# A change to a kernel

A Trainium2 kernel in raw Bass. Each change is traced through the code before it is run; then its result is given, and at the end why.

## The inputs

From the reference program:

~~~python
D_MODEL = 1024
BATCH = 1
SEQ = 512
DEPTH = 1
MIX_WIDTH = D_MODEL
MLSTM_WIDTH = D_MODEL // 2
MLSTM_HEADS = 4
MLSTM_HEAD_DIM = MLSTM_WIDTH // MLSTM_HEADS
CHUNK = 64
CONV_WIDTH = 4
POOL_WIDTH = MIX_WIDTH - MLSTM_WIDTH
POOL_WINDOWS = (2, 4, 8, 16)
POOL_GROUP = POOL_WIDTH // len(POOL_WINDOWS)
N_IN = 4 * MLSTM_WIDTH + 2 * MLSTM_HEADS + POOL_WIDTH
MEM_LEN = 256
XATTN_HEADS = 4
XATTN_HEAD_DIM = D_MODEL // XATTN_HEADS
N_EXPERTS = 16
N_GROUPS = 4
EXPERTS_PER_GROUP = N_EXPERTS // N_GROUPS
TOP_K = 2
D_EXPERT = D_MODEL // 4
MOE_BLOCK = 128
DEEPNORM_ALPHA = (2 * DEPTH) ** 0.25
DEEPNORM_BETA = (8 * DEPTH) ** -0.25
LN_EPS = 1e-5
GRID_W = 64
CTX_LEN = 256
N_MIXERS = 3
HY_ORDER = 2
HY_FILTER_WIDTH = 64
HY_EMB_DIM = 33
HY_INNER_MLPS = 2
HY_DECAY_TARGET = 1e-2
HY_SHORT_DECAY_PCT = 0.3
HY_LONG_DECAY_PCT = 1.5
RW_HEAD_DIM = 64
RW_HEADS = D_MODEL // RW_HEAD_DIM
RW_DECAY_LORA = max(32, int(round(1.8 * D_MODEL ** 0.5 / 32)) * 32)
RW_GN_EPS = 64e-5
def setup_inputs(seed=0):
    out = dict(first_inputs(seed))
    for name, value in second_inputs(seed + 1).items():
        if name != "x":
            out[name + "_2"] = value
    return out
def setup_inputs(seed=0):
    import zlib
    import numpy as np
    out = dict(_drawn_inputs(seed))
    spreads = {}
    factors = {'b_i': 64.0,
     'head_norm_g': 4.231,
     'router_bias': 2.877,
     'ln_moe_b': 2.857,
     'hy_b_in_2': 3.639,
     'hy_conv_b_2': 3.456,
     'hy_f_b1_2': 2.795,
     'hy_f_freq_2': 8.0,
     'hy_b_out_2': 3.732,
     'pool_scale': 3.311}
    for name, (base, spread) in spreads.items():
        noise = np.random.default_rng([zlib.crc32(name.encode()), seed]).standard_normal(out[name].shape)
        drawn = base * np.exp(spread * noise) if base else spread * noise
        out[name] = __import__('jax').numpy.asarray(drawn.astype(out[name].dtype))
    for name, factor in factors.items():
        out[name] = (out[name] * factor).astype(out[name].dtype)
    return out
~~~

## The kernel

This version passes the check below. Parts that the changes do not touch are left out, as marked.

~~~python
from contextlib import ExitStack
import numpy as np
import concourse.bass as bass
from concourse import mybir
P = 128
D = 1024
KD = D // P
S = 512
ST = S // P
MEM = 256
HEADS = 4
DH = 128
XDH = 256
NE = 16
# ... lines 15 to 20 left out
CAP = 64
# ... lines 22 to 26 left out
UNIT = 2048
COLS = UNIT // KD
# ... lines 29 to 40 left out
AX = mybir.AxisListType.X
# ... lines 42 to 53 left out
MOD_EARLY = 16
# ... lines 55 to 132 left out
class Count:
    def __init__(self, sem):
        self.sem, self.n, self.i, self.per, self.first = sem, 0, None, 0, 0
    def at(self, more=0):
        v = self.n + more
        return v if self.i is None else v + self.i * self.per
    def inc(self, ins, by=1):
        ins.then_inc(self.sem, by)
        self.n += by
# ... lines 142 to 148 left out
        self.psum, self.banks = psum, banks
        self.filled, self.emptied = Count(filled), Count(emptied)
    def bank(self, more=0):
        return self.psum[:, self.banks[(self.filled.n + more) % len(self.banks)], :]
def build(nc, ins, out):
    with ExitStack() as ctx:
        def sb(name, shape):
            return ctx.enter_context(nc.sbuf_tensor(name, shape, F32))
        def sem(name):
            return ctx.enter_context(nc.semaphore(name))
# ... lines 159 to 161 left out
        def part(name, shape):
            return ctx.enter_context(nc.sbuf_tensor(name, shape, F32R))
# ... lines 164 to 167 left out
        arena = under("arena", [P, 6, KD * S])
        arena_low = [part(f"arena_low{r}", [P, KD * S]) for r in range(6)]
        psum = ctx.enter_context(nc.psum_tensor("psum", [P, 8, 512], F32))
        ones = sb("ones", [P, P])
# ... lines 172 to 199 left out
        acol = sb("acol", [P, 2, ST, HEADS])
# ... lines 201 to 206 left out
        def head_stat(h, n):
            return route[:, 5, 16 * h + 4 * n:16 * h + 4 * n + 4]
        def vcol(name, j):
            return vec[:, VAT[name] + j:VAT[name] + j + 1]
        def region(r, at=0, tiles=KD, width=S):
            return arena[:, r, at:at + tiles * width].rearrange("p (k n) -> p k n", k=tiles)
        def low_region(r, at=0, tiles=KD, width=S):
            return arena_low[r][:, at:at + tiles * width].rearrange("p (k n) -> p k n", k=tiles)
        mod_in = [arena[:, 5, UNIT * b:UNIT * b + UNIT].rearrange("p (k n) -> p k n", k=KD) for b in range(2)]
        mod_in.append(ring[:, RING, :].rearrange("p (k n) -> p k n", k=KD))
        mod_in += [arena[:, 2, UNIT * b:UNIT * b + UNIT].rearrange("p (k n) -> p k n", k=KD) for b in range(2)]
        mod_sum = [scratch[:, 0, 0:COLS], scratch[:, 0, COLS:2 * COLS], arena[:, 4, 3840:4096],
                   route[:, 1:5, :].rearrange("p a n -> p (a n)")]
        def modulation_slot(u):
            return u % 3 if u < MOD_EARLY else 2 + (u - MOD_EARLY) % 3
        def modulation_use(u):
            return u // 3 + 1 if u < MOD_EARLY else (6 if (u - MOD_EARLY) % 3 == 0 else 1) + (u - MOD_EARLY) // 3
        def summed_at(u):
            return scratch[:, 1, COLS:2 * COLS] if u % MOD_SUMS == 2 and u > MOD_EARLY else mod_sum[u % MOD_SUMS]
# ... lines 226 to 232 left out
        arg = arena[:, 4, 0:512]
        zfeat, fw1 = arena[0:EMB, 4, 1024:1536], arena[0:EMB, 4, 768:896]
        fw2 = arena[0:HW, 4, 512:768].rearrange("p (n m) -> p n m", n=2)
        k_out = ring[:, RING1, :].rearrange("p (a j n) -> p a j n", a=2, j=4)
        fw3 = ring[:, RING1 + 1, :]
        window = [ring[:, RING1 + 2, 1024 * b:1024 * b + 1024].rearrange("p (k n) -> p k n", k=ST) for b in range(2)]
        x = region(0)
# ... lines 240 to 246 stand in the diff
        rows = [arena[0:HEADS, 4, 1584 + 512 * n:2096 + 512 * n] for n in range(4)]
        mixed = region(5)
        decays = [region(2, 2048 * b, ST) for b in range(2)]
        centred = [region(4, 512 * b, ST, P) for b in range(2)]
        squares = region(4, 1024, ST, P)
# ... lines 252 to 263 left out
        x_blk = [arena[:, 4, D * r:D * r + D] for r in range(2)]
# ... lines 265 to 267 left out
        y_blk = [arena[:, 5, 6 * FE + D * r:6 * FE + D * r + D] for r in range(2)]
# ... lines 269 to 305 left out
        moe2_slot = [ring[:, n, :] for n in range(WHOLE)] + [arena[:, 1, UNIT * b:UNIT * b + UNIT] for b in range(2)]
        moe2_slot += [arena[:, 2, UNIT:2 * UNIT], arena[:, 3, UNIT:2 * UNIT]]
        aff_t = arena[0:NE, 4, 2560:3072]
        work_t = arena[0:NE, 4, 3072:3584]
        mask_t = arena[0:NE, 4, 3584:4096]
# ... lines 311 to 321 left out
        s_ma, s_ea = sem("act_filled"), sem("act_emptied")
# ... lines 323 to 326 left out
        s_const = sem("pool_consts")
# ... lines 328 to 337 left out
        s_step = sem("dve_step")
# ... lines 339 to 355 left out
        s_row = sem("rows_ready")
        s_largest = sem("largest_filled")
        s_score = sem("scores_filled")
# ... lines 359 to 366 stand in the diff
        s_hn = sem("head_scaled")
        s_turn = sem("head_turned")
        s_ho = sem("head_out")
# ... lines 370 to 419 left out
        note = {}
        block = ctx.enter_context(nc.Block())
        @block.sync
        def _(sp):
# ... lines 424 to 434 left out
                sp.dma_start(dst, src).then_inc(arrived[slot_], 16)
                used.n += 1
                turn[0] += 1
# ... lines 438 to 444 stand in the diff
                    .then_inc(s_min[b], 16)
            half = UNIT // 2
            sp.dma_start(x[:, 0:2, :], ins["x"][:, 0:2, :]).then_inc(s_x[0], 16)
# ... lines 448 to 453 left out
            small = [(vec[:], ins["vecs"]), (wgate_in, ins["wgate"]), (gbias[:], ins["gbias"]),
                     (poolw, ins["poolw"]), (pool16[:], ins["pool16"]),
                     (router[:], ins["router"]), (rbias[:], ins["rbias"].broadcast_to([P, NE])),
                     (lower[:], ins["lower"][:, 0:EPG, 0:EPG].broadcast_to([P, EPG, EPG]))]
# ... lines 458 to 470 left out
            for u in range(RING, 14):
                for n in range(2 * (u - RING) + 3, 2 * (u - RING) + 5):
                    if n <= MOD_EARLY:
                        modulation_in(n)
                load(ins["stream"][BASE["in"] + u])
            for u in range(MOD_EARLY + 1, MOD_EARLY + 3):
                modulation_in(u)
            sp.wait_ge(s_ho, HEADS)
            sp.dma_start(mem_t, ins["mem"]).then_inc(s_mem, 16)
            for u in range(16):
                load(ins["stream"][BASE["xkv"] + u])
                if u == 0:
                    for n in range(MOD_EARLY + 3, MOD_EARLY + 6):
                        modulation_in(n)
                if u in (2, 3):
                    modulation_in(MOD_EARLY + 4 + u)
# ... lines 487 to 578 left out
        def _(pool):
            pool.memset(ones[:], 1.0).then_inc(s_const, 1)
            pool.memset(mean_w[:], 1.0 / D).then_inc(s_const, 1)
            pool.memset(ident[:], 0.0).then_inc(s_const, 1)
            pool.memset(wgate[:], 0.0).then_inc(s_wpad, 1)
            pool.memset(tiny[:], 0.0).then_inc(s_const, 1)
            pool.memset(slot[:], -1.0).then_inc(s_const, 1)
            pool.memset(aff[:], 0.0).then_inc(s_const, 1)
            pool.memset(zero[:], 0.0).then_inc(s_const, 1)
            pool.wait_ge(s_const, 7)
            pool.affine_select(out=ident[:], in_=ident[:], compare_op=ALU.not_equal, fill=1.0, base=0,
# ... lines 590 to 595 stand in the diff
                pool.tensor_tensor(w[:, 0:4], w[:, 0:4], w[:, 4:8], ALU.add).then_inc(s_mstep, 1)
                pool.wait_ge(s_mstep, 2 * u + 1)
                pool.tensor_tensor(w[:, 0:2], w[:, 0:2], w[:, 2:4], ALU.add).then_inc(s_mstep, 1)
                pool.wait_ge(s_mstep, 2 * u + 2)
# ... lines 600 to 606 left out
            for u in range(MOD_EARLY):
                modulation(u)
            for h in range(HEADS):
                for n, j in enumerate(KEYS):
                    pool.wait_ge(s_exp, ST * h + n + 1)
                    blk = decays[h % 2][:, j, P * j:P * j + P]
                    pool.affine_select(out=blk, in_=blk, compare_op=ALU.is_ge, fill=0.0, base=0,
                                       pattern=[[1, P]], channel_multiplier=-1).then_inc(s_tri, 1)
            for u in range(MOD_EARLY, 24):
                modulation(u)
            pool.affine_select(out=tri[:], in_=ones[:], compare_op=ALU.is_ge, fill=0.0, base=0,
                               pattern=[[1, P]], channel_multiplier=-1).then_inc(s_const, 1)
            pool.iota(first64[:], pattern=[[CAP, NE]], base=0, channel_multiplier=0,
                      allow_small_or_imprecise_dtypes=True).then_inc(s_const, 1)
            pool.iota(steps64[:], pattern=[[CAP, 8]], base=CAP, channel_multiplier=0,
                      allow_small_or_imprecise_dtypes=True).then_inc(s_const, 1)
            pool.iota(token_no[:], pattern=[[P, ST]], base=0, channel_multiplier=1,
                      allow_small_or_imprecise_dtypes=True).then_inc(s_const, 1)
# ... lines 625 to 654 left out
            for t in range(ST - 1):
                at = slice(P * t, P * t + P)
                if t < 2:
                    pool.wait_ge(s_ea, ROWS_BACK + 2 * t + 2)
# ... lines 659 to 672 left out
        def _(pe):
# ... lines 674 to 679 left out
            def begin(b):
                if b.filled.i is not None or b.filled.n >= len(b.banks):
                    pe.wait_ge(b.emptied.sem, b.filled.at(1 - len(b.banks)))
                return b.bank()
            def mm(o, lhs, rhs, start, stop, ends=None, tr=False):
                if tr:
                    ins_ = pe.transpose(o, lhs, rhs)
                else:
                    ins_ = pe.matmul(o, lhs, rhs, start=start, stop=stop)
                if ends is not None:
                    ends.filled.inc(ins_)
                elif owed:
                    ins_.then_inc(owed.pop(0), 1)
                return ins_
            def begin_next(b):
                if b.filled.n + 1 >= len(b.banks):
                    pe.wait_ge(b.emptied.sem, b.filled.at(2 - len(b.banks)))
                return b.bank(1)
            def read(b, ago=0):
                pe.wait_ge(b.emptied.sem, b.filled.at(-ago))
# ... lines 700 to 806 left out
            def layer_norm(src, sq, ready, means=token_means):
# ... lines 808 to 812 left out
                along_rows(ln_stat[:, 1, :], lambda: pe.wait_ge(s_rstd, HEADS + ln_no[0]), 6)
            def modulation(first, b=bk_a):
                o = begin(b)
                for u in range(first, first + 2):
                    pe.wait_ge(s_mod, u + 1)
                    for j in range(2):
                        ins_ = mm(o[:, 2 * (u - first) + j:2 * (u - first) + j + 1],
                                  summed_at(u)[:, P * j:P * j + P], ones[:, 0:1], True, True)
                    if u == first:
                        ins_.then_inc(s_msum, 1)
                mm(o[:, 4:5], ident[:], ones[:, 0:1], True, True).then_inc(s_msum, 1)
                mm(o[:, 4:5], ident[:], ones[:, 0:1], True, True, b)
            pe.wait_ge(s_const, 9)
# ... lines 826 to 854 left out
            note["u"] = bk_a.filled.n
# ... lines 856 to 866 left out
            for n in range(2):
                for t in range(ST):
                    at = HEADS * (ST * n + t)
                    mm(o[:, at:at + HEADS], rows[3 * n][:, P * t:P * t + P], ident[0:HEADS, 0:HEADS],
# ... lines 871 to 876 left out
            score_of = [psum[:, 0, :], psum[:, 1, P:S], psum[:, 3, 2 * P:S], psum[:, 1, 0:P]]
            def largest(h):
                if h:
                    pe.wait_ge(s_exp, ST * h)
                pick = ident[0:HEADS, h:h + 1].broadcast_to([HEADS, P])
                mm(psum[:, 2, :], pick, rows[2], True, True).then_inc(s_largest, 1)
            def scores(h):
                for n, j in enumerate(KEYS):
                    if h:
# ... lines 886 to 907 stand in the diff
                    pe.wait_ge(s_ho, h)
# ... lines 909 to 914 stand in the diff
                if h + 1 < HEADS:
                    largest(h + 1)
                    scores(h + 1)
# ... lines 918 to 920 left out
            bk_m = Banks(psum, [0, 1, 2, 3], s_mix, s_mixe)
            mix_w = [split_unit() for _ in range(2)]
            mix_o = [bk_m.bank(n) for n in range(4)]
            for last in range(2):
                for n in range(4):
                    for i, k in enumerate(MIXERS):
# ... lines 927 to 931 left out
                        at = COLS * k + P * (n % 2)
                        product(mix_o[n], [w_[:, at:at + P] for w_ in mix_w[n // 2]],
                                [f_high[:, k, :], mixed_low[:, k, :]], i == 0, i == KD - 1, bk_m)
                    if not last and n == 0:
# ... lines 936 to 943 stand in the diff
            project(2, f_high, mixed_low, bk_d, then=lambda u: modulation(MOD_EARLY + 2 + 2 * u, bk_d))
            def mixed_in(k):
                if k < 4:
# ... lines 947 to 949 left out
            def after_values(u):
                if u == 0:
                    pe.wait_ge(s_rstd, HEADS + ln_no[0])
# ... lines 953 to 964 left out
            note["scores"] = bk_d.filled.n
# ... lines 966 to 972 left out
            for h in range(HEADS):
                if h + 1 < HEADS:
# ... lines 975 to 984 left out
                note["o_x", h] = bk_a.filled.n
# ... lines 986 to 1001 left out
                           b if last else None)
            router_logits(0, x, lambda k: pe.wait_ge(s_lno, KD + k + 1), bk_a)
            note["router"] = bk_a.filled.n
# ... lines 1005 to 1011 stand in the diff
                for t2 in range(t):
                    mm(o[:, NE * t:NE * t + NE], ones[:], chosen[:, t2, :], t2 == 0, False)
                mm(o[:, NE * t:NE * t + NE], tri[:], chosen[:, t, :], t == 0, True)
            for t in range(ST):
                mm(o[:, NE * ST:NE * ST + NE], ones[:], chosen[:, t, :], t == 0, t == ST - 1,
# ... lines 1017 to 1026 left out
            def block_turned(p):
# ... lines 1028 to 1037 left out
                note["x_blk", p] = bk_d.filled.n
            def up(p):
                o = begin(bk_d)
                pe.wait_ge(s_ed, note["x_blk", p])
# ... lines 1042 to 1051 left out
                note["up", p] = bk_d.filled.n
            def hidden_turned(p):
# ... lines 1054 to 1059 left out
                note["hid_t", p] = bk_a.filled.n
            def down(p):
                w = [unit() for _ in range(experts_of(p))]
                pe.wait_ge(s_ea, note["hid_t", p])
# ... lines 1064 to 1252 left out
            with pe.Fori(0, NE // 2) as i:
# ... lines 1254 to 1284 left out
                pe.wait_ge(s_ea, bk_a.filled.at(-2))
# ... lines 1286 to 1306 left out
        def _(act):
            bk = Banks(psum, [0, 1, 2, 3], s_ma, s_ea)
# ... lines 1309 to 1311 left out
            def take():
                act.wait_ge(s_ma, bk.filled.at(1))
# ... lines 1314 to 1316 left out
            def empty(o, dst, func=ACT.Identity, **more):
                bk.emptied.inc(act.activation(dst, o, func, **more))
# ... lines 1319 to 1333 left out
            def layer_norm(cen, sq, gain, shift, dst, parted=False, then=lambda k: None):
                for k in range(KD):
                    act.wait_ge(s_lnc, KD * ln_no[0] + k + 1)
                    act.activation(sq[:, k, :], cen[:, k, :], ACT.Square).then_inc(s_lnq, 1)
# ... lines 1338 to 1356 left out
            def modulation(first):
                empty(take()[:, 0:4], modc[:, 2 * first:2 * first + 4])
            def modulation_products(u):
                b = modulation_slot(u)
                act.wait_ge(s_min[b], 16 * modulation_use(u))
                for k in range(KD):
                    ins_ = act.activation(mod_in[b][:, k], mod_in[b][:, k], ACT.Copy, scale=csil[:, k:k + 1])
                    if k == KD - 1:
                        ins_.then_inc(s_mprod, 1)
            act.wait_ge(s_const, 9)
# ... lines 1367 to 1377 left out
            high_parts.inc(act.activation(w_high[0][:, half:UNIT], ring[:, 0, half:UNIT], ACT.Copy))
# ... lines 1379 to 1388 left out
            def gate_rows():
                act.wait_ge(s_gb, 1)
                step.inc(act.activation(rows[2], rows[2], ACT.Exp, scale=-1.0))
# ... lines 1392 to 1398 left out
            for n in range(KD):
                act.wait_ge(s_ed, note["qk"] + n + (1 if n < 2 else 2))
# ... lines 1401 to 1403 left out
                if n in (5, 7):
                    modulation(n - 5)
                if n == 1:
                    gate_rows()
# ... lines 1408 to 1417 stand in the diff
                modulation_products(8 + 2 * u)
                modulation_products(9 + 2 * u)
            for h in range(HEADS):
                empty(take(), o_gate[:, h, :], ACT.Sigmoid)
# ... lines 1422 to 1429 left out
            for g in range(4):
                if g:
                    act.wait_ge(s_pool, g)
                empty(take(), u_pad[:, 16:528])
# ... lines 1434 to 1437 left out
            for g in range(4):
                o = take()
                high(f_high[:, 4 + g, :], o, ACT.Identity, scale=vcol("pool_scale", g))
                empty(o, mixed[:, 4 + g, :], scale=vcol("pool_scale", g))
            o = take()
            empty(o[:, 0:2 * ST * HEADS], acol[:].rearrange("p a t h -> p (a t h)"))
            note["acol"] = bk.emptied.at()
            act.wait_ge(s_ea, bk.emptied.at())
# ... lines 1446 to 1452 stand in the diff
            exps(0)
            split()
# ... lines 1455 to 1463 stand in the diff
                    act.wait_ge(s_ho, h)
                    high(f_high[:, h - 1, :], mixed[:, h - 1, :])
            act.wait_ge(s_ho, HEADS)
            high(f_high[:, HEADS - 1, :], mixed[:, HEADS - 1, :])
            split(2)
            modulation_products(MOD_EARLY)
            modulation_products(MOD_EARLY + 1)
# ... lines 1471 to 1473 left out
            modulation_products(MOD_EARLY + 2)
            modulation_products(MOD_EARLY + 3)
            split(2)
            modulation_products(MOD_EARLY + 4)
            modulation_products(MOD_EARLY + 5)
            split()
            def values(u):
                for m in range(2):
                    o = take()
                    empty(o[:, 0:COLS], v_x[:, m, COLS * u:COLS * u + COLS])
# ... lines 1484 to 1488 left out
            for n in range(KD):
                o = take()
                empty(o[:, 0:MEM], k_x[:, n, :])
                if n % 2 == 1:
                    split()
                if n in (3, 5):
                    modulation_products(MOD_EARLY + 6 + (n - 3) // 2)
# ... lines 1496 to 1502 left out
            for n in range(KD):
                empty(take(), q_x[:, n, :])
                if n % 2 == 1:
                    split()
            def exps_x(h):
                p_exp = p_exps[h % 2]
                for t in range(ST):
                    act.wait_ge(s_ed, note["scores"] + ST * h + t + 1)
# ... lines 1511 to 1513 left out
            for h in range(HEADS):
                for m in range(2):
                    empty(take(), p_t[:, m, :])
                if h + 1 < HEADS:
# ... lines 1518 to 1530 left out
            def row_out(t):
                act.wait_ge(s_ea, bk.emptied.at())
                act.dma_start(x_rows[P * t:P * t + P, :], x_tok[:, t, :]).then_inc(s_xrow, 16)
            rows_of_tokens(x_tok, row_out)
            def silu_of(p):
                held = CAP * experts_of(p)
                act.wait_ge(s_md, note["up", p])
                o = psum[:, 4 + (note["up", p] - 1) % 4, :]
                act.activation(silu1[0:held, p % 2, :], o[0:held, 0:FE], ACT.Silu).then_inc(s_si1, 1)
            def block_out(p):
# ... lines 1541 to 1545 left out
                act.wait_ge(s_ea, bk.emptied.at())
                act.dma_start(y_places[P * p:P * p + held, :], y_blk[p % 2][0:held, :]).then_inc(s_yst[p % 2], 16)
            def spectrum_out(f, odd):
# ... lines 1549 to 1552 left out
                if odd and f + 1 < CHUNKS:
                    act.wait_ge(s_ea, bk.emptied.at())
# ... lines 1555 to 1571 left out
            def normal_rows(t):
                over, shift = row_stat(t, 14), row_stat(t, 15)
# ... lines 1574 to 1578 left out
                act.activation(x_tok[:, t, :], x_tok[:, t, :], ACT.Identity, bias=shift, scale=over).then_inc(s_rown, 1)
            def rows_out(t, half):
                o = take()
                for n in range(4):
                    k = 4 * half + n
                    ins_ = act.activation(x[:, k, P * t:P * t + P], o[:, P * n:P * n + P], ACT.Identity,
# ... lines 1585 to 1672 left out
        def _(dve):
            bk = Banks(psum, [4, 5, 6, 7], s_md, s_ed)
# ... lines 1675 to 1677 left out
            def take():
                dve.wait_ge(s_md, bk.filled.at(1))
# ... lines 1680 to 1686 left out
            def after_bank():
                dve.wait_ge(s_ed, bk.emptied.at())
            def do(ins_):
                step.inc(ins_)
            def after():
                dve.wait_ge(s_step, step.at())
            def tt(dst, a, b, op):
                return dve.tensor_tensor(dst, a, b, op)
            def ts(dst, a, s1, op0, s2=None, op1=None):
                if op1 is None:
                    return dve.tensor_scalar(dst, a, s1, None, op0)
                return dve.tensor_scalar(dst, a, s1, s2, op0, op1)
            def stt(dst, a, scal, b, op0, op1):
                return dve.scalar_tensor_tensor(out=dst, in0=a, scalar=scal, in1=b, op0=op0, op1=op1)
# ... lines 1701 to 1747 left out
            dve.wait_ge(s_const, 9)
# ... lines 1749 to 1757 left out
            low_parts.inc(tt(w_low[0][:, half:UNIT], ring[:, 0, half:UNIT], w_high[0][:, half:UNIT].bitcast(F32),
# ... lines 1759 to 1763 left out
            def gate_rows():
                o = take()
                do(ts(rows[0], o[0:HEADS, :], gbias[:, 0:1], ALU.add))
                done(ts(rows[1], o[32:32 + HEADS, :], gbias[:, 1:2], ALU.add))
                after_bank()
                stt(rows[2], rows[1], -1.0, rows[1], ALU.mult, ALU.max).then_inc(s_gb, 1)
                dve.wait_ge(s_gl, 1)
                do(stt(rows[1], rows[1], 0.0, rows[2], ALU.min, ALU.subtract))
# ... lines 1772 to 1778 left out
                ts(rows[2], rows[1], -1.0, ALU.mult).then_inc(s_row, 1)
                tt(rows[3], rows[3], rows[1], ALU.add).then_inc(s_row, 1)
            for n in range(KD):
                z = take()
                do(ts(conv[:, n, :], z, vcol("conv", 24 + n), ALU.mult))
                for back in range(1, 4):
                    after()
                    ins_ = stt(conv[:, n, back:S], z[:, 0:S - back], vcol("conv", 8 * (3 - back) + n),
                               conv[:, n, back:S], ALU.mult, ALU.add)
                    if back == 3:
                        done(ins_)
                    else:
                        do(ins_)
# ... lines 1792 to 1795 left out
            def network(n):
# ... lines 1797 to 1799 left out
                done(ts(a, o, b_col, ALU.add, fvec[:, 1:2], ALU.mult))
                after_bank()
                do(ts(r, a, 1.0 / TWO_PI, ALU.mult, ROUND, ALU.add))
                after()
                do(ts(r, r, ROUND, ALU.subtract))
                after()
                do(stt(a, r, -PI_HI, a, ALU.mult, ALU.add))
                after()
                do(stt(a, r, -PI_LO, a, ALU.mult, ALU.add))
                after()
                ts(a, a, -PI_IN, ALU.max, PI_IN, ALU.min).then_inc(s_mlp, 1)
            for n in range(3):
# ... lines 1812 to 1817 stand in the diff
                dve.wait_ge(s_ea, note["u"] + g + (1 if g < 2 else 2))
                after()
                cur, lo = u_pad, 0
# ... lines 1821 to 1826 left out
                do(stt(mixed[:, g, :], cur[:, 16:528], 1.0 / POOLW[g], u_pad[:, 16:528], ALU.mult, ALU.subtract))
# ... lines 1828 to 1830 left out
                if g == 1:
                    split()
            for g in range(4):
# ... lines 1834 to 1841 stand in the diff
                    dve.wait_ge(s_score, ST * h + (n + 1 if n < 2 else ST))
# ... lines 1843 to 1862 stand in the diff
                after()
            def scale(h):
                over, dev, sq = [head_stat(h, n) for n in (1, 2, 3)]
                dve.wait_ge(s_sq, ST * (h + 1))
                do(tt(dev, sq, over, ALU.mult))
                after()
                do(tt(dev, dev, over, ALU.mult))
                after()
                do(ts(dev, dev, 1.0 / DH, ALU.mult, LN_EPS, ALU.add))
                after()
                dve.reciprocal(dev, dev).then_inc(s_rv, 1)
                inv_var[0] += 1
# ... lines 1875 to 1882 stand in the diff
                    .then_inc(s_ho, 1)
            weigh(0)
            split()
# ... lines 1886 to 1892 stand in the diff
                if h:
                    low(mixed_low[:, h - 1, :], mixed[:, h - 1, :], f_high[:, h - 1, :])
            gated(HEADS - 1)
            low(mixed_low[:, HEADS - 1, :], mixed[:, HEADS - 1, :], f_high[:, HEADS - 1, :])
# ... lines 1897 to 1899 left out
            for n in range(4):
                dve.wait_ge(s_mix, n + 1)
                stt(region(1)[:, n, :], x[:, n, :], ALPHA, psum[:, n, :], ALU.mult, ALU.add).then_inc(s_mixe, 1)
            modulation(MOD_EARLY)
# ... lines 1904 to 1906 left out
            for u in range(2):
                for n in range(4 + 2 * u, 6 + 2 * u):
                    done(stt(region(1)[:, n, :], x[:, n, :], ALPHA, take(), ALU.mult, ALU.add))
                modulation(MOD_EARLY + 2 + 2 * u)
# ... lines 1911 to 1921 left out
            def low_o_x(h):
                for n in range(2 * h, 2 * h + 2):
                    dve.wait_ge(s_ea, note["o_x", h] + n % 2 + 1)
                    low(o_x_low[:, n, :], o_x[:, n, :], f_high[:, n, :])
            def shifted(h):
                if h >= 2:
                    dve.wait_ge(s_pread, h - 1)
                for t in range(ST):
                    o = take()
                    do(dve.tensor_reduce(soft(h, t, 0), o[:, 0:MEM], AX, ALU.max))
                    after()
                    done(ts(p_exps[h % 2][:, t, :], o[:, 0:MEM], soft(h, t, 0), ALU.subtract))
            shifted(0)
            for h in range(HEADS):
                p_exp = p_exps[h % 2]
                for t in range(ST):
# ... lines 1938 to 1940 left out
                    ts(p_exp[:, t, :], p_exp[:, t, :], soft(h, t, 2), ALU.mult).then_inc(s_xp, 1)
                if h + 1 < HEADS:
# ... lines 1943 to 1945 left out
            low_o_x(HEADS - 1)
            for n in range(KD):
                if n in (2, 4):
                    split()
                done(stt(region(2)[:, n, :], x[:, n, :], ALPHA, take(), ALU.mult, ALU.add))
            after_bank()
            layer_norm(region(2), region(2))
            dve.wait_ge(s_ea, note["router"])
# ... lines 1954 to 1957 left out
            equal = ptmp[:, 0, 128:192].rearrange("p (t e f) -> p t e f", e=4, f=4)
            above = ptmp[:, 0, 192:256].rearrange("p (t e f) -> p t e f", e=4, f=4)
            lower4 = lower[:].rearrange("p (o e) f -> p o e f", o=1).broadcast_to([P, ST, 4, 4])
            def of_tokens(row):
# ... lines 1962 to 1968 stand in the diff
            q = 0
            for i_ in range(4):
                for j_ in range(i_ + 1, 4):
                    do(tt(pairs[:, :, q], sel4[:, :, i_], sel4[:, :, j_], ALU.add))
# ... lines 1973 to 1975 left out
            do(dve.tensor_reduce(best, pairs, AX, ALU.max))
            after()
            def ranks(dst, val):
                by_token = val.rearrange("p (t f) -> p t f", f=4)
                of = by_token.rearrange("p t (o f) -> p t o f", o=1).broadcast_to([P, ST, 4, 4])
                to = by_token.rearrange("p t (e o) -> p t e o", o=1).broadcast_to([P, ST, 4, 4])
# ... lines 1982 to 1988 left out
                do(dve.tensor_reduce(dst.rearrange("p (t e) -> p t e", e=4), equal, AX, ALU.add))
# ... lines 1990 to 1992 left out
            do(ts(in_group, group_rank, 0.0, ALU.is_equal))
            after()
            def to_experts(g):
                return g.rearrange("p (t g o) -> p t g o", g=4, o=1).broadcast_to([P, ST, 4, 4])
            def to_groups(m):
                return m.rearrange("p (t o m) -> p t o m", o=1, m=4).broadcast_to([P, ST, 4, 4])
# ... lines 1999 to 2004 left out
            do(dve.tensor_reduce(of_best.rearrange("p (t m) -> p t m", m=4),
                                 mine.rearrange("p (t g m) -> p t m g", g=4, m=4), AX, ALU.add))
# ... lines 2007 to 2011 left out
            for k in range(2):
                do(ts(is_k[k], local_rank, float(k), ALU.is_equal))
# ... lines 2014 to 2022 left out
            own = ptmp[:, 1, 128:136]
# ... lines 2024 to 2064 left out
            ts(place_of[:].rearrange("p k t -> p (k t)"), own, float(PLACES - 1), ALU.min).then_inc(s_place, 1)
# ... lines 2066 to 2076 left out
            for n in range(2 * ST):
                ins_ = ts(low_hot[:, n, :], iota[:], rest[:, n:n + 1], ALU.is_equal,
                          token_no[:, n % ST:n % ST + 1], ALU.mult)
            ins_.then_inc(s_hot, 1)
# ... lines 2081 to 2086 left out
            ts(spill_expert[:], spilled[0:1, :], float(NE - 1), ALU.min).then_inc(s_spill, 1)
# ... lines 2088 to 2186 left out
            def rows_out(t, half):
                dve.wait_ge(s_ma, ROWS_BACK + 2 * t + half + 1)
                o = psum[:, (2 * t + half) % 4, :]
                for n in range(4):
                    k = 4 * half + n
                    ins_ = ts(x[:, k, P * t:P * t + P], o[:, P * n:P * n + P], vcol("ln_moe_g", k), ALU.mult,
                              vcol("ln_moe_b", k), ALU.add)
                ins_.then_inc(s_rowe, 1)
# ... lines 2195 to 2201 left out
            dve.wait_ge(s_astep, note["last_rows"])
# ... lines 2203 to 2217 left out
            for n in range(3 * KD):
                dst = u_hy[n // KD][:, n % KD, :]
                dve.wait_ge(s_ea, note["u_hy"] + n + 1)
# ... lines 2221 to 2240 left out
            def times_spectrum(i):
                dve.wait_ge(s_kin[i % 2], 16 * (i // 2 + 1))
                for j in range(4):
# ... lines 2244 to 2247 left out
                    ins_ = tt(by_ks[i % 2][:, j], o, ks, ALU.mult)
# ... lines 2249 to 2251 left out
            def update(i):
                order, q = i // QUARTERS, i % QUARTERS
                for n in range(2):
# ... lines 2255 to 2259 left out
                    stt(z[:, 0:HALF], o[:, 0:HALF], plus, z[:, 0:HALF], ALU.mult, ALU.add).then_inc(s_zu, 1)
# ... lines 2261 to 2263 left out
                    stt(z[:, 0:HALF], o[:, HALF:S], plus, z[:, 0:HALF], ALU.mult, ALU.add).then_inc(s_zu, 1)
# ... lines 2265 to 2297 left out
            for n in range(KD):
                dve.wait_ge(s_ea, note["hyout"] + n + 1)
# ... lines 2300 to 2312 left out
            for t in range(ST):
                ins_ = ts(l3[:, t, :], o[:, NE * t:NE * t + NE], route[:, 1, t:t + 1], ALU.subtract)
# ... lines 2315 to 2328 left out
            for t in range(ST):
                ins_ = ts(aff[:, t, 0:NE], l3[:, t, :], route[:, 2, 8 + t:9 + t], ALU.mult)
                if t == ST - 1:
                    ins_.then_inc(s_aff, 1)
                else:
                    do(ins_)
            dve.wait_ge(s_ea, note["aff_t"])
# ... lines 2336 to 2348 left out
            ts(mask_t, work_t, 1.0, ALU.subtract).then_inc(s_top, 1)
# ... lines 2350 to 2352 left out
            def one_hot(first, gated):
                for t in range(ST):
                    for e in range(2):
                        place = slot[:, t, bass.ds(first + e, 1)]
                        at = slice(CAP * e, CAP * e + CAP)
                        if gated:
                            ins_ = ts(onehot_g[:, t, at], iota[:, 0:CAP], place, ALU.is_equal,
                                      aff[:, t, bass.ds(first + e, 1)], ALU.mult)
                        else:
                            ins_ = ts(onehot[:, t, at], iota[:, 0:CAP], place, ALU.is_equal)
                        if t == ST - 1 and e == 1:
                            ins_.then_inc(s_ohg if gated else s_oh, 1)
# ... lines 2365 to 2368 left out
            with dve.Fori(0, NE // 2) as i:
                bk.filled.enter(i, 16)
                bk.emptied.enter(i, 16)
                dve.wait_ge(s_ma, 12 * i + note["moe2_a"] + 1)
                one_hot(2 * i + 2, False)
                one_hot(2 * i, True)
                for n in range(4):
                    o = take()
                    dve.wait_ge(s_ea, 12 * i + note["moe2_a"] + n + 1)
# ... lines 2378 to 2471 left out
def kernel(**inputs):
# ... lines 2473 to 2479 left out
    ins = {name[3:]: nc.dram_tensor(name, v.shape, F32, kind="ExternalInput").ap() for name, v in arrays.items()}
    ins["spectra"] = nc.dram_tensor("in_spectra", (4, P, 8, 512), F32, kind="Internal").ap()
# ... lines 2482 to 2486 left out
~~~

## The check

Each version is built for the chip and then run in the instruction-level simulator with its race detector on. The run must end, and the outputs must be finite and agree with the reference within bounds. A version can fail by a data race, a semaphore race, a deadlock, NaN or inf, wrong values, a read of memory that it has not written, or a refusal by the build. The simulator fills memory that was never written with NaN and refuses most reads of bytes that still belong to an earlier tile. The race detector takes semaphore waits and drains, with what follows from them, as order. Queue order serves between TensorE's matmuls and transposes, except in the row-tile case below; on another engine it does not order a compute instruction's write after an earlier compute instruction's read, whatever the distance. It also counts as data races, when nothing orders them, two engines on one PSUM bank and 32-partition quadrant, reads included; two matmuls from different row tiles of one tiling mode into one bank and quadrant; and two Pool instructions in which different Q7 cores both read or both write the same 16 partitions, the cores being counted from each operand's start partition. A wait on an engine's compute instruction covers its earlier compute instructions. Most reads of SBUF or PSUM bytes last written under another tensor's name are refused, padding included.

## Change 1, to the kernel above

~~~diff
--- before.py
+++ after.py
@@ -240,7 +240,18 @@
         qk = region(1)
         conv = qk
         x_low, mixed_low = low_region(2), low_region(5)
-        v_tok, o_gate = region(3, 0, ST), region(3, 2048, ST)
+        o_gate = region(3, 2048, ST)
+        def values_at(t, h):
+            at, r = 257 * (2 * t + h // 2) + 128 * (h % 2), 3
+            if t == ST - 1 and h == HEADS - 1:
+                at, r = 3632, 4
+            return arena[:, r, at + h % 2:at + h % 2 + DH], arena[:, r, at:at + DH + 1]
+        def values_of(h, tiles):
+            at = 257 * (h // 2) + 129 * (h % 2)
+            return arena[:, 3, 0:514 * tiles].rearrange("p (t n) -> p t n", t=tiles)[:, :, at:at + DH]
+        def weighted(h):
+            at = 512 * 4 if h % 2 == 0 else 512 * 5 + 336
+            return psum.rearrange("p b n -> p (b n)")[:, at:at + 176 * ST].rearrange("p (t n) -> p t n", t=ST)
         u_pad = arena[:, 4, 0:528]
         pool_a = arena[:, 4, 528:1056]
         pool_b = arena[:, 4, 1056:1584]
@@ -359,8 +370,7 @@
         s_exp = sem("decay_exp")
         s_tri = sem("decay_masked")
         s_decay = sem("decay_weighted")
-        s_num, s_den = sem("num_filled"), sem("den_filled")
-        s_cen, s_denr = sem("head_centred"), sem("den_read")
+        s_num, s_denr = sem("num_filled"), sem("den_read")
         s_sq = sem("head_squares")
         s_rv = sem("inverse_var")
         s_rstd = sem("rstd")
@@ -438,7 +448,7 @@
             def modulation_in(u):
                 b = modulation_slot(u)
                 if u in (MOD_EARLY + 1, MOD_EARLY + 2):
-                    sp.wait_ge(s_den, HEADS - 2 + u - MOD_EARLY)
+                    sp.wait_ge(s_num, HEADS - 2 + u - MOD_EARLY)
                 elif u >= 3:
                     sp.wait_ge(s_mod, u - 1 if u == MOD_EARLY else u - 2)
                 sp.dma_start(mod_in[b].rearrange("p k n -> p (k n)"), ins["stream"][BASE["mod"] + u])\
@@ -590,6 +600,10 @@
                                pattern=[[-1, P]], channel_multiplier=1).then_inc(s_const, 1)
             pool.iota(iota[:], pattern=[[1, P]], base=0, channel_multiplier=0,
                       allow_small_or_imprecise_dtypes=True).then_inc(s_const, 1)
+            pool.memset(arena[:, 3, 0:257 * 7].rearrange("p (i n) -> p i n", i=7)[:, :, DH:DH + 1], 1.0)\
+                .then_inc(s_const, 1)
+            pool.memset(values_at(ST - 1, HEADS - 2)[1][:, DH:DH + 1], 1.0).then_inc(s_const, 1)
+            pool.memset(values_at(ST - 1, HEADS - 1)[1][:, 0:1], 1.0).then_inc(s_const, 1)
             def modulation(u):
                 acc, w = summed_at(u), mod_in[modulation_slot(u)]
                 pool.wait_ge(s_mprod, u + 1)
@@ -886,22 +900,16 @@
                         pe.wait_ge(s_decay, ST * (h - 1) + (n + 1 if n < 2 else ST))
                     mm(score_of[j], qk[:, 4 + h, P * j:P * j + P], qk[:, h, P * j:S], True, True).then_inc(s_score, 1)
             def head(h):
-                d = decays[h % 2]
+                d, o = decays[h % 2], weighted(h)
                 pe.wait_ge(s_decay, ST * (h + 1))
                 if h >= 2:
-                    pe.wait_ge(s_cen, h - 1)
-                for t in range(ST):
+                    pe.wait_ge(s_hn, h - 1)
+                for t in range(ST) if h % 2 == 0 else (1, 2, 3, 0):
+                    if h and t == (0 if h % 2 else ST - 1):
+                        pe.wait_ge(s_hn, h)
                     for j in range(t + 1):
-                        ins_ = mm(psum[:, 4 + h % 2, P * t:P * t + P], d[:, j, P * t:P * t + P],
-                                  v_tok[:, j, P * h:P * h + P], j == 0, j == t)
+                        ins_ = mm(o[:, t, 0:DH + 1], d[:, j, P * t:P * t + P], values_at(j, h)[1], j == 0, j == t)
                 ins_.then_inc(s_num, 1)
-                if h:
-                    pe.wait_ge(s_denr, h)
-                for t in range(ST):
-                    at = ST * h + t
-                    for j in range(t + 1):
-                        ins_ = mm(psum[:, 6, at:at + 1], d[:, j, P * t:P * t + P], ones[:, 0:1], j == 0, j == t)
-                ins_.then_inc(s_den, 1)
             def turned(h):
                 pe.wait_ge(s_hn, h + 1)
                 if h:
@@ -909,6 +917,7 @@
                 for t in range(ST):
                     ins_ = mm(psum[:, 7, P * t:P * t + P], centred[h % 2][:, t, :], ident[:], True, True, tr=True)
                 ins_.then_inc(s_turn, 1)
+            pe.wait_ge(s_const, 12)
             largest(0)
             scores(0)
             for h in range(HEADS):
@@ -936,8 +945,6 @@
                         turned(HEADS - 1)
                     if last and n % 2 == 1:
                         used()
-            pe.wait_ge(s_cen, HEADS)
-            pe.wait_ge(s_denr, HEADS)
             pe.wait_ge(s_ho, HEADS)
             modulation(MOD_EARLY, bk_d)
             mix_at = bk_d.filled.n
@@ -1005,7 +1012,7 @@
             to_tokens(x)
             o = begin(bk_d)
             keep_busy(o, 7)
-            pe.wait_ge(s_const, 12)
+            pe.wait_ge(s_const, 15)
             pe.wait_ge(s_pick, 1)
             chosen = route[:, 5, :].rearrange("p (t e) -> p t e", e=NE)
             for t in range(ST):
@@ -1408,10 +1415,13 @@
                 if n in (1, 3, 5):
                     modulation_products(n + 1)
                     modulation_products(n + 2)
+            note["v"] = bk.filled.n
             for u in range(2):
                 for t in range(ST):
                     o = take()
-                    empty(o[:, 0:COLS], v_tok[:, t, COLS * u:COLS * u + COLS])
+                    for n in range(2):
+                        ins_ = act.activation(values_at(t, 2 * u + n)[0], o[:, DH * n:DH * n + DH], ACT.Identity)
+                    bk.emptied.inc(ins_)
                 split()
                 modulation(4 + 2 * u)
                 network(u)
@@ -1446,7 +1456,7 @@
             def exps(h):
                 act.wait_ge(s_largest, h + 1)
                 if h >= 2:
-                    act.wait_ge(s_den, h - 1)
+                    act.wait_ge(s_num, h - 1)
                 for j in KEYS:
                     act.activation(decays[h % 2][:, j, P * j:S], psum[:, 2, P * j:S], ACT.Exp,
                                    bias=acol[:, 0, j, h:h + 1]).then_inc(s_exp, 1)
@@ -1455,9 +1465,9 @@
             for h in range(HEADS):
                 if h + 1 < HEADS:
                     exps(h + 1)
-                act.wait_ge(s_cen, h + 1)
+                act.wait_ge(s_denr, h + 1)
                 for t in range(ST):
-                    act.activation(squares[:, t, :], centred[h % 2][:, t, :], ACT.Square,
+                    act.activation(squares[:, t, :], weighted(h)[:, t, h % 2:h % 2 + DH], ACT.Square,
                                    accum_out=head_stat(h, 3)[:, t:t + 1]).then_inc(s_sq, 1)
                 rstd(head_stat(h, 2), head_stat(h, 2))
                 if h:
@@ -1812,6 +1822,22 @@
                 split()
                 network(n)
             split()
+            def along(columns):
+                return columns.rearrange("p (t o) -> p t o", o=1).broadcast_to([P, columns.shape[1], P])
+            def centre_values(h):
+                mean, own = head_stat(h, 0), ST if h < 2 else ST - 1
+                do(dve.tensor_reduce(mean[:, 0:own], values_of(h, own), AX, ALU.add))
+                if own < ST:
+                    do(dve.tensor_reduce(mean[:, own:ST], values_at(own, h)[0], AX, ALU.add))
+                after()
+                do(ts(mean, mean, -1.0 / DH, ALU.mult))
+                after()
+                tt(values_of(h, own), values_of(h, own), along(mean[:, 0:own]), ALU.add)
+                if own < ST:
+                    tt(values_at(own, h)[0], values_at(own, h)[0], mean[:, own:ST].broadcast_to([P, DH]), ALU.add)
+            dve.wait_ge(s_ea, note["v"] + 2 * ST)
+            for h in range(HEADS):
+                centre_values(h)
             dve.wait_ge(s_mod, MOD_EARLY)
             do(dve.memset(u_pad[:, 0:16], 0.0))
             for g in range(4):
@@ -1834,8 +1860,6 @@
                 dve.wait_ge(s_ea, note["u"] + 6 + g + 1)
                 low(mixed_low[:, 4 + g, :], mixed[:, 4 + g, :], f_high[:, 4 + g, :])
             dve.wait_ge(s_ea, note["acol"])
-            def along(columns):
-                return columns.rearrange("p (t o) -> p t o", o=1).broadcast_to([P, ST, P])
             def weigh(h):
                 score_of = [psum[:, 0, :], psum[:, 1, P:S], psum[:, 3, 2 * P:S], psum[:, 1, 0:P]]
                 for n, j in enumerate(KEYS):
@@ -1843,20 +1867,13 @@
                     dve.wait_ge(s_tri, ST * h + n + 1)
                     d = decays[h % 2][:, j, P * j:S]
                     stt(d, score_of[j], DH ** -0.5, d, ALU.mult, ALU.mult).then_inc(s_decay, 1)
-            def centre(h):
-                mean, over = head_stat(h, 0), head_stat(h, 1)
-                o, den = psum[:, 4 + h % 2, :].rearrange("p (t n) -> p t n", t=ST), psum[:, 6, ST * h:ST * h + ST]
+            def floor(h):
+                over, den = head_stat(h, 1), weighted(h)[:, :, DH * (1 - h % 2)]
                 dve.wait_ge(s_num, h + 1)
-                do(dve.tensor_reduce(mean, o, AX, ALU.add))
-                after()
-                do(ts(mean, mean, -1.0 / DH, ALU.mult))
-                after()
-                tt(centred[h % 2], o, along(mean), ALU.add).then_inc(s_cen, 1)
-                dve.wait_ge(s_den, h + 1)
-                do(dve.tensor_copy(over, den))
-                after()
-                stt(over, den, -1.0, over, ALU.mult, ALU.max).then_inc(s_denr, 1)
+                dve.tensor_copy(over, den).then_inc(s_denr, 1)
                 dve.wait_ge(s_denr, h + 1)
+                do(stt(over, den, -1.0, over, ALU.mult, ALU.max))
+                after()
                 do(tt(over, over, acol[:, 1, :, h], ALU.max))
                 after()
                 do(dve.reciprocal(over, over))
@@ -1875,8 +1892,7 @@
                 dve.wait_ge(s_rstd, inv_var[0])
                 do(tt(dev, dev, over, ALU.mult))
                 after()
-                dve.wait_ge(s_cen, h + 1)
-                tt(centred[h % 2], centred[h % 2], along(dev), ALU.mult).then_inc(s_hn, 1)
+                tt(centred[h % 2], weighted(h)[:, :, h % 2:h % 2 + DH], along(dev), ALU.mult).then_inc(s_hn, 1)
             def gated(h):
                 dve.wait_ge(s_turn, h + 1)
                 stt(mixed[:, h, :], psum[:, 7, :], vcol("head_g", h), o_gate[:, h, :], ALU.mult, ALU.mult)\
@@ -1886,7 +1902,7 @@
             for h in range(HEADS):
                 if h + 1 < HEADS:
                     weigh(h + 1)
-                centre(h)
+                floor(h)
                 if h:
                     gated(h - 1)
                 scale(h)
@@ -1962,7 +1978,7 @@
                 return row.rearrange("p (o e) -> p o e", o=1).broadcast_to([P, ST, NE])
             def per_token(a):
                 return a.rearrange("p (t e) -> p t e", t=ST)
-            dve.wait_ge(s_const, 13)
+            dve.wait_ge(s_const, 16)
             do(tt(per_token(sel), per_token(score), of_tokens(rbias[:]), ALU.add))
             after()
             sel4 = sel.rearrange("p (g m) -> p g m", m=4)
~~~

### Trace

1. Hunks in order.
 - `v_tok` becomes `values_at`/`values_of` in arena region 3, with one tile in region 4. `weighted(h)` places head outputs in PSUM banks 4 to 6.
 - `s_den` and `s_cen` go; `s_denr` stays.
 - `modulation_in` waits on `s_num`.
 - Pool gains three memsets of ones, each incrementing `s_const`.
 - PE `head` writes 129 columns per tile and waits on `s_hn`; the `s_den` block goes.
 - PE gains a `s_const` 12 wait, loses the `s_cen`/`s_denr` waits, and a later 12 becomes 15.
 - ACT writes values in two pieces, takes `note["v"]`, waits on `s_num` in `exps`, and squares straight from PSUM after `s_denr`.
 - DVE gains `centre_values`; `centre` becomes `floor`; `scale` reads PSUM; 13 becomes 16.

2. Value layout. For t=0, h=0 the slot is 0..128, with ones at 128. For h=1, `at` is 128, ones at 128 and values at 129..256. For t=1, h=2 the slot index is 3, `at` 771, ones at 899. For t=3, h=2 the index is 7, `at` 1799, values to 1926 and ones at 1927, below `o_gate` at 2048. t=3, h=3 would run to 2055, so it goes to region 4 at 3632: ones at 3632, values 3633..3760. `rows[3]` ends at 1584+1536+512 = 3632 exclusive, and `mod_sum[2]` starts at 3840. No overlap among the printed users.

3. Are all ones written? The strided memset covers indices 0..6 at column 128. The two others cover 1927 and, in region 4, 3632. All use the name `arena`, and `pe.wait_ge(s_const, 12)` precedes head 0.

4. `s_const` count: seven memsets, the `ident` select 8, iota 9, new memsets 10 to 12, then tri 13, first64 14, steps64 15, token_no 16. The old waits of 9, 12 and 13 become 9, 15 and 16, so each still names the same instruction.

5. `centre_values`. `values_of(3, 3)` starts at 257+129 = 386, and `values_at(0,3)[0]` starts at 385+1 = 386, which agrees. `values_of(0, 4)` views 0..2055 but slices only 128 columns per tile, the last at 1542..1669. DVE waits `s_ea` for `note["v"] + 2 * ST` before reading. The sum has `after()` before the scaling, and the scaling has one before the add. PE's read of the centred values follows `s_decay`, incremented by later DVE instructions, which covers the adds. Centring values over the feature axis per token commutes with the weighting, so the head output has zero feature mean as before.

6. PSUM columns of `weighted`. Even h starts at 2048: tiles at 2048, 2224 and 2400 (to 2528) lie in bank 4, and tile 3 at 2576..2704 lies in bank 5. Odd h starts at 2896: tile 0 is 2896..3024 in bank 5, and tiles 1 to 3 at 3072, 3248 and 3424..3552 lie in bank 6. No matmul crosses a bank. Bank 5 is shared between parities.

7. Does PE write a bank while another head is being read? h=1: tiles 1, 2, 3 go to bank 6, then `pe.wait_ge(s_hn, h)` with 1 before tile 0, so head 0 has been scaled. h=2: `s_hn` 1 before bank 4, and `s_hn` 2 before tile 3 in bank 5. h=3: `s_hn` 2 before bank 6, and 3 before tile 0. The `s_hn` increment is on the scaling multiply, which follows `s_sq`, so ACT's reads are covered too. Each group in a bank finishes before the next opens, so clearing of written bits does no harm. Cleared on the PE side.

8. Could `s_hn` deadlock head 1? `scale(0)` needs `s_sq`, ACT's squares of head 0, `s_denr` 1 and `s_num` 1. None needs head 1's matmuls. `exps(1)` needs scores and `largest` for head 1; with h below 2 it has no `s_num` wait. The printed part has no cycle.

9. Do ACT and DVE touch the head's PSUM together? DVE, in `floor(h)`: `dve.tensor_copy(over, den).then_inc(s_denr, 1)`, then `dve.wait_ge(s_denr, h + 1)`, then `do(stt(over, den, -1.0, over, ALU.mult, ALU.max))`. Here `den` is `weighted(h)[:, :, DH * (1 - h % 2)]`, still PSUM. ACT: `act.wait_ge(s_denr, h + 1)`, then the Square activation from `weighted(h)[:, t, ...]`.
 For h=0 the copy takes `s_denr` to 1. That one value releases both ACT's square of tile 0 in bank 4 and DVE's `stt`, which reads columns 2176, 2352 and 2528 of bank 4 and 2704 of bank 5. Different columns do not help: the Trainium skill's PSUM page says two engines on one bank and quadrant collide even when both only read.

10. Does anything else order that pair? ACT's `s_largest` and `exps` waits before the squares come from PE and say nothing of the `stt`. `exps(1)` comes before the `s_denr` wait. The `stt` increments only `s_step`, and no printed ACT wait names it before the squares. In reverse, DVE waits for `s_sq` only inside `scale`, after `floor`. The pair is open for every head: for h=3, `s_denr` 4 releases both on banks 5 and 6. Before the change, `den` was in bank 6 and the squares read `centred` in SBUF, so the early release is new with the moved increment.

11. Remaining places. `scale` reads PSUM after `s_sq` of 4(h+1), so it is ordered behind the squares. `centred[h % 2]` is written after `s_sq`; PE's turning of head h-2 is behind `gated(h-2)`, which waits `s_turn`. `gated` uses bank 7, apart from banks 4 to 6. The DVE instruction takes only one PSUM tensor, `den`, with `over` in SBUF, so it is legal. Removed final waits on `s_cen` and `s_denr` are covered by `s_ho` of 4. `exps(h)` waiting `s_num` of h-1 covers the last matmul reading the reused decay buffer.

12. Weighing: the layout, counts and PE ordering hold. The `stt` second read of `den` against ACT's squares in the same bank, both released by `s_denr`, has no order from head 0 onward. The forecast is a data race, reported as a PSUM bank conflict between VectorE and ScalarE.

Verdict before the run: it fails with a data race (chance of passing: 4 in 100).

### Result

The version failed with a data race.

~~~text
PsumBankConflict: PSUM bank conflict (core 0): Activation READ(psum) and the earlier DVE READ(psum) both use PSUM bank 4, partitions 0-31, and nothing orders them: the earlier instruction is DVE instruction #133 and engine Activation is only synchronized with DVE instructions through #132.
Prior Instruction I-9809 : DVE TensorScalarPtr wait:S[den_read]>=1 out=[dt.float32@route_set+324:[[384, 128], [1, 4]]] in=[dt.float32@psum_set+2176:[[4096, 128], [176, 4]], -1, dt.float32@route_set+324:[[384, 128], [1, 4]]] op0=AluOpType.mult reverse0=False op1=AluOpType.max reverse1=False apply_transpose=False is_tensor_scalar_addr=False is_scalar_tensor_tensor=True is_tensor_tensor_scan=False negate_second_output=False  update:S[dve_step]++1
Current Instruction I-8366 : ACT Activation wait:S[den_read]>=1 out=[dt.float32@arena_set+17408:[[24576, 128], [1, 128]], dt.float32@route_set+332:[[384, 128], [1, 1]]] in=[dt.float32@psum_set+2048:[[4096, 128], [1, 128]], 0, 1, 0] func=ActivationFunctionType.Square  update:S[head_squares]++1
~~~

## Trying a fix

Step 9 found it: I-9809 is the `stt` in `floor(0)`, reading bank 4 from column 2176; I-8366 is ACT's tile 0 square from 2048. Both need `den_read` at 1. DVE #132 is the copy. Taking the absolute value from the SBUF copy keeps that early release.

~~~diff
--- before.py
+++ after.py
@@ -1873,5 +1873,5 @@
                 dve.tensor_copy(over, den).then_inc(s_denr, 1)
                 dve.wait_ge(s_denr, h + 1)
-                do(stt(over, den, -1.0, over, ALU.mult, ALU.max))
+                do(stt(over, over, -1.0, over, ALU.mult, ALU.max))
                 after()
                 do(tt(over, over, acol[:, 1, :, h], ALU.max))
~~~

The copy becomes the only PSUM read in `floor`, so `s_denr` truly marks its end. The wait on `s_denr` already orders the copy before the SBUF read of `over`, and the result is still the larger of the value and its negative. No count changes. `scale` reads PSUM only after `s_sq`. The remaining risk is a second conflict or stale read that the first fault hid, perhaps in left-out lines. Chance of passing: 88 in 100.

The patched version passed the check.

The pass bears out the cause: with the second read of `den` moved to SBUF, no bank conflict is reported at any head; the patched version was not run on a chip. The patch cures the fault. It gives up no overlap and no part of the change, since `s_denr` still rises on the copy, and it adds no wait. The printed lines show no other place to mend.

## Why change 1 failed

The rule in the Trainium skill's PSUM page is that two engines may not use one bank and quadrant at once, reads included; the check counts two such accesses as a data race when nothing orders them. Before the change the squares read `centred` in SBUF, so no ACT access could meet the `stt` in PSUM. By that page a chip would be harmed if the reads overlap: colliding readers mostly get wrong data and the run ends with status 1004 (not run).

The trace in hindsight. Steps 9 and 10 decided it, and the message confirms them for head 0; the same pair at later heads was not reported by a run.

Step 2 is false in "No overlap among the printed users": `mask_t = arena[0:NE, 4, 3584:4096]` covers 3632..3760 on the first 16 partitions. It belongs to the later routing, and the patched version passes with it, so it is no fault.

Step 8 is false in saying that `exps(1)` needs the scores of head 1: `exps` waits for `s_largest` and reads bank 2 only, and PE issues `largest(h + 1)` before `scores(h + 1)`. Its finding of no cycle does not depend on that.

The bank starts in step 6, the value slots in step 2 and the `s_const` counts in step 4 hold on a recount. The pass of the patched version settles the layout, centring and `s_hn` doubts for the simulator only.

To carry over. When a change makes a second engine read PSUM directly on an existing semaphore, check every access of the first engine to that bank and quadrant, reads included. Each must be ordered either before the second engine's read, as the copy in `floor` is by `s_denr`, or after it, as the multiply in `scale` is by `s_sq`.
